# A change to a kernel

A Trainium2 kernel in raw Bass. Each change is traced through the code before it is run; then its result is given, and at the end why.

## The inputs

From the reference program:

~~~python
D_MODEL = 1024
BATCH = 1
SEQ = 256
DEPTH = 1
D_MIX = 512
N_BRANCH = 3
GLA_HEADS = 4
GLA_DK = 64
GLA_DV = 128
GLA_RANK = 16
GLA_TAU = 16.0
GLA_CHUNK = 64
POOL_WINDOWS = (2, 4, 8, 16)
POOL_GROUPS = 4
POOL_GC = D_MIX // POOL_GROUPS
MOBA_HEADS = 8
MOBA_DH = D_MIX // MOBA_HEADS
MOBA_BLOCK = 256
MOBA_TOPK = 3
MOBA_QBLOCK = 128
D_FF = -(-8 * D_MODEL // (3 * 256)) * 256
EPS = 1e-6
NEG = -1e30
IN_SIZES = (GLA_HEADS * GLA_DK, GLA_HEADS * GLA_DK, GLA_HEADS * GLA_DV, GLA_RANK,
            GLA_HEADS * GLA_DV, D_MIX, D_MIX, D_MIX, D_MIX, N_BRANCH * D_MODEL)
D_IN = sum(IN_SIZES)
D_FF_2 = 2816
HEAD_DIM = 64
NSA_HEADS = 8
NSA_KV_GROUPS = 2
NSA_HPG = NSA_HEADS // NSA_KV_GROUPS
CMP_BLOCK = 32
CMP_STRIDE = 16
CMP_HIDDEN = 256
SEL_BLOCK = 64
SEL_TOP_N = 16
SEL_Q_BLOCK = 64
WINDOW = 512
WIN_Q_BLOCK = 128
FOX_HEADS = 8
FOX_Q_BLOCK = 128
MEM_LEN = 256
MEM_HEADS = 4
MEM_HEAD_DIM = D_MODEL // MEM_HEADS
NUM_BUCKETS = 32
MAX_DISTANCE = 128
RMS_EPS = 1e-6
def setup_inputs(seed=0):
    out = dict(first_inputs(seed))
    for name, value in second_inputs(seed + 1).items():
        if name != "x":
            out[name + "_2"] = value
    return out
def setup_inputs(seed=0):
    import zlib
    import numpy as np
    out = dict(_drawn_inputs(seed))
    spreads = {}
    factors = {'gla_b_g': 2.933,
     'ffn1_norm_2': 8.0,
     'mix_norm_2': 8.0,
     'cmp_pos_k_2': 8.0,
     'cmp_pos_v_2': 3.42,
     'mem_q_norm_2': 8.0,
     'mem_kv_norm_2': 8.0,
     'ffn2_norm_2': 23.991,
     'final_norm_2': 8.378}
    for name, (base, spread) in spreads.items():
        noise = np.random.default_rng([zlib.crc32(name.encode()), seed]).standard_normal(out[name].shape)
        drawn = base * np.exp(spread * noise) if base else spread * noise
        out[name] = __import__('jax').numpy.asarray(drawn.astype(out[name].dtype))
    for name, factor in factors.items():
        out[name] = (out[name] * factor).astype(out[name].dtype)
    return out
~~~

## The kernel

This version passes the check below. Parts that the changes do not touch are left out, as marked.

~~~python
import itertools
from contextlib import ExitStack
import numpy as np
import concourse.bass as bass
from concourse import mybir
F32 = mybir.dt.float32
F32R = mybir.dt.float32r
U8 = mybir.dt.uint8
ALU = mybir.AluOpType
ACT = mybir.ActivationFunctionType
AX = mybir.AxisListType.X
NEG = -1e30
EPS = 1e-6
T = 256
D = 1024
# ... lines 16 to 23 left out
    return np.concatenate([np.arange(a, b) for a, b in spans])
def weight_chunks():
# ... lines 26 to 44 left out
    def memory(n):
# ... lines 46 to 72 left out
    units, chunks, at, held = [], {}, 0, []
# ... lines 74 to 88 left out
MASKS = [1, 2, 4, 8, 16, 32, 64]
C_ID, C_CM, C_INV, C_ROW, C_RST = 0, 128, 512, 576, 577
C_ALL = 577 + 256
def constants():
    f = np.float32
    c = np.zeros((128, C_ALL), f)
# ... lines 95 to 101 stand in the diff
    c[:, C_RST:C_RST + 256] = (np.arange(256) % 64 != 0)
    t = np.arange(128)
    s = t[:, None]
    masks = [(s // (2 * m) == t // (2 * m)) & (s % (2 * m) < m) & (t % (2 * m) >= m) for m in MASKS]
    masks = np.stack(masks + [s == t], 1).astype(np.uint8).reshape(128, 8 * 128)
    slope = (2.0 ** (-8.0 * (np.arange(8) + 1) / 8)).astype(f)
    parts = []
    for qb in range(2):
# ... lines 110 to 112 left out
        parts.append(np.where(k <= tq, b, NEG).astype(f).reshape(128, -1))
    alibi = np.concatenate(parts, 1)
    hot = np.zeros((33, 512), f)
    dist = 255 - np.arange(512)
    n = np.maximum(dist, 0)
    large = 16 + (np.log(np.maximum(n, 1).astype(f) / f(16)) / f(np.log(8.0)) * f(16)).astype(np.int32)
# ... lines 119 to 128 stand in the diff
    COLS[_n] = (sum(w for _, w in COLS.values()), _w)
N_COLS = sum(w for _, w in COLS.values())
class Signal:
    counting = True
    def __init__(self, sem):
        self.sem, self.n, self.value = sem, 0, {}
    def did(self, *key):
        self.n += 1
        if Signal.counting:
            self.value[key] = self.n
        assert self.value[key] == self.n, (self.sem.name, key)
        return self.sem, 1
    def at(self, *key):
        return self.sem, self.value.get(key, 0) if Signal.counting else self.value[key]
# ... lines 143 to 145 left out
    def at(self):
        return self.sem, 16 * self.times
class Line:
    def __init__(self, e):
        self.e, self.seen = e, {}
    def wait_ge(self, sem, value):
        if self.seen.get(sem.name, 0) < value:
            self.seen[sem.name] = value
            self.e.wait_ge(sem, value)
# ... lines 155 to 160 left out
class Banks:
    def __init__(self, tiles, full, out):
        self.tiles, self.sem_full, self.sem_out, self.where = tiles, full, out, {}
# ... lines 164 to 166 left out
    def take(self, ring, *key):
        first, n = (0, 4) if ring == "big" else (4, 4)
# ... lines 169 to 171 left out
        self.where[key] = (b, self.uses[b])
# ... lines 173 to 181 left out
    def filled(self, *key):
        return self.sem_full[self.where[key][0]], 1
    def out(self, *key):
        b, n = self.where.get(key, (4, 0))
        return self.sem_out[b], n
    def emptied(self, *key):
        return self.sem_out[self.where.get(key, (4, 0))[0]], 1
class Split:
    def __init__(self, hi, lo, first, ready, second=None):
        self.hi, self.lo, self.first, self.ready, self.second = hi, lo, first, ready, second
    def of(self, f, n):
        hi, lo, first = self.second if self.second and f >= 4 else (self.hi, self.lo, self.first)
# ... lines 194 to 205 left out
for _n in range(4):
    PRODUCTS[f"gg{_n}"] = ("a", "n3")
for _n in range(2):
    for _name, _of in (("br0", "gla"), ("br1", "pool"), ("br2", "yc"), ("wo", "mixed"), ("up1", "ofox"), ("up0", "onsa"),
                       ("mo", "y"), ("co", "co"), ("f0dn", "f0"), ("f1dn", "f1"), ("f2dn", "f2")):
        PRODUCTS[f"{_name}{_n}"] = ("a", _of)
for _n in range(11):
# ... lines 213 to 219 stand in the diff
for _i in (3, 5, 6):
    STEPS[f"first{_i}"], STEPS[f"second{_i}"] = 2, 3 if _i == 5 else 4
for _i in range(3):
    for _n in range(11):
        STEPS[f"turn{_i}_{_n}"] = 3
THEN = {"fox": ("sel", 0), "sel": ("win", 2)}
def order(chunks, n_units):
    left, split = {}, [0]
# ... lines 228 to 246 left out
    def do(name):
        yield "do", name, 0, 0
# ... lines 249 to 300 left out
    moba = False
    for n in range(6):
        yield from product(f"gt{n}")
        if not moba and "gla" not in left:
            spawn("pool")
            spawn("moba")
            moba = True
# ... lines 308 to 327 left out
    for c in range(11):
        yield from product(f"f1gu{c}", {0: {2: lambda: do("put_by")}, 3: {1: lambda: do("mixer2")}}.get(c, {}))
        spawn(f"turn1_{c}")
        if c == 4:
            spawn("rel")
    yield from product("f1dn0", {10: drain})
# ... lines 334 to 340 stand in the diff
    spawn("gf_tokens")
    spawn("decay")
    for name in ("vf", "kf"):
        yield from product(name)
    spawn("fox")
# ... lines 346 to 351 left out
    yield from drain("fox")
# ... lines 353 to 355 left out
    yield from drain("cmp", "sel", "win")
# ... lines 357 to 376 left out
def build(nc, io):
    with ExitStack() as ctx:
# ... lines 379 to 385 left out
            def new(self, name, shape, dt=F32, off=None):
                size = (int(np.prod(shape[1:])) * (1 if dt == U8 else 4) + 31) // 32 * 32
                o = self.off if off is None else off
                if off is None:
                    self.off += size
                assert max(self.off, o + size) <= limit, (name, self.off - limit)
                return nc.alloc_sbuf_tensor_at(self.tag + name, shape, dt, offset=o)
# ... lines 393 to 403 left out
        cst = fix.new("cst", [128, C_ALL])
# ... lines 405 to 451 left out
        alibi = m1.new("alibi", [128, 8 * 384], off=r2 + 16384)
# ... lines 453 to 466 left out
        xrow = ff.new("xrow", [128, 2, 512], off=late)
        assert ff.off <= late
        m2 = Region("m2_", arena)
# ... lines 470 to 476 stand in the diff
        PT2 = m2.new("PT", [128, 16, 128])
        w1_off = m2.off
        w1 = [m2.new(f"w1{i}", [128, 16, 256], off=w1_off + 16384 * i) for i in range(2)]
        y2 = m2.new("y", [128, 2, D])
        P0 = m2.new("P0", [128, 8, 128], off=m2.off)
# ... lines 482 to 487 stand in the diff
        ksw = m2.new("ksw", [128, 2, T])
        vsw = m2.new("vsw", [128, 2, 256])
        rel = m2.new("rel", [128, 8 * 384])
        R = [m2.new(f"R{i}", [128, 16, 32]) for i in range(2)]
        w2k = m2.new("w2k", [128, 2, 128])
        w2v = m2.new("w2v", [128, 2, 64])
        gel = [m2.new(f"gel{i}", [128, 2, 30], off=whi[1][i].manual_sbuf_range[1]) for i in range(2)]
        Pc = m2.new("Pc", [128, 2, 8, 16], off=m2.off)
# ... lines 496 to 503 left out
        fx = m2.new("fx", [128, 3, 256], off=onsa.manual_sbuf_range[0])
        quarter = [m2.new(f"quarter{i}", [128, 256], off=onsa.manual_sbuf_range[0] + 3072 * (1 - i)) for i in range(2)]
        folding = m2.new("folding", [128, 32], off=whi[1][2].manual_sbuf_range[1])
        hot = m2.new("hot", [128, 512], off=onsa.manual_sbuf_range[0])
# ... lines 508 to 513 stand in the diff
        oT_hi = cm.new("oT_hi", [128, 8, T], F32R)
        oT_lo = cm.new("oT_lo", [128, 8, T], F32R)
        cm.off += 8192
        cqT = cm.new("cqT", [128, 8, T])
# ... lines 518 to 528 left out
        def bcast(ap, n):
            return bass.AP(tensor=ap.tensor, offset=ap.offset, ap=[[0, 128], [1, n]])
# ... lines 531 to 533 left out
        ps = Banks(banks, [sem(f"bank{i}_full") for i in range(8)], [sem(f"bank{i}_out") for i in range(8)])
# ... lines 535 to 537 left out
        def signal(name):
            signals.append(Signal(sem(name)))
            return signals[-1]
# ... lines 541 to 545 left out
        gated = signal("gates_mixed")
        silu, hid_v, hid_h, hid_l = (signal(n) for n in ("ffn_silu", "ffn_product", "ffn_upper", "ffn_lower"))
        rms_v = signal("rms_product")
        gla_a, gla_v = signal("gla_activations"), signal("gla_elementwise")
        pool_g, pool_v = signal("pool_windows"), signal("pool_difference")
# ... lines 551 to 563 stand in the diff
        units, chunks, _ = unit_plan()
        plan = list(order(chunks, len(units)))
        ends = {name: chunks[name][-1] for name in chunks}
        loaded = {u: PRODUCTS[name][0] != "a" for name in chunks for u in chunks[name]}
        def slot(ws, u):
            return ws[loaded[u]][u % NSPL]
        class Norm:
# ... lines 571 to 574 left out
            def wide(self, p=128, n=2):
# ... lines 576 to 619 left out
        def score_pairs(name, qb):
            lower, upper = ((0, 2, 4, 6), (1, 3, 5, 7)) if name in ("moba", "fox") else ((0, 1, 2, 3), (4, 5, 6, 7))
            if qb == 0:
                return [((0, lower), (1, upper))]
            return [((0, lower[:2]), (1, upper[:2])), ((2, lower[2:]), (3, upper[2:]))]
# ... lines 625 to 630 left out
        PB2 = {"moba": ((P01, Pb1), (PT01, PT1)), "fox": ((P0f, Pb2), (PT0f, PT2)), "sel": ((P0, Pb2), (PcT, PT2)), "win": ((P0, Pb2), (PcT, PT2))}
        FEATURES = {"moba": "yc", "fox": "ofox", "win": "onsa"}
        def stat_of(name, what, qb):
# ... lines 634 to 641 stand in the diff
            going = {}
            for what, name, j, u in plan:
                if what == "split":
                    if split:
                        split(u)
                elif what == "unit":
                    if unit:
                        unit(name, j, u)
                elif what == "end":
                    if name in (end or {}):
                        end[name]()
                elif what == "do":
                    if name in (do or {}):
                        do[name]()
                elif name in (tasks or {}):
                    if name not in going:
                        going[name] = tasks[name]()
                    next(going[name], None)
            for name, task in going.items():
                assert next(task, "over") == "over", name
        def tensor(q):
            e = q.e
            ps.restart()
            def unit(name, j, u):
# ... lines 666 to 676 left out
                first, last = j == 0, j == len(ids) - 1
                if u < NFIRST:
                    for k in range(kt):
                        q.wait_ge(*xs.ready(k0 + k))
                        q.wait_ge(*w_lo.at(u, k))
                        for f in range(n // 128):
                            o = out[f // 2][:, 256 * (f % 2):256 * (f % 2) + 256]
                            c = slice(128 * f, 128 * f + 128)
                            e.matmul(o, hi[:, k, c], xs.h(k0 + k), start=first and k == 0 and f % 2 == 0, stop=False,
                                     skip_group_check=True)
                            e.matmul(o, lo[:, k, c], xs.h(k0 + k), start=False, stop=False, skip_group_check=True)
                            r = e.matmul(o, hi[:, k, c], xs.l(k0 + k), start=False, stop=last and k == kt - 1,
                                         skip_group_check=True)
                    r.then_inc(*used.did(u))
                    return
                for k in range(kt):
                    q.wait_ge(*xs.ready(k0 + k))
# ... lines 694 to 705 left out
                elif kind == "b":
                    for f in range(n // 128):
                        o = out[f // 2][:, 256 * (f % 2):256 * (f % 2) + 256]
                        c = slice(128 * f, 128 * f + 128)
                        for k in range(kt):
                            e.matmul(o, hi[:, k, c], xs.h(k0 + k), start=first and k == 0 and f % 2 == 0, stop=False,
                                     skip_group_check=True)
                            e.matmul(o, lo[:, k, c], xs.h(k0 + k), start=False, stop=False, skip_group_check=True)
                            r = e.matmul(o, hi[:, k, c], xs.l(k0 + k), start=False, stop=last and k == kt - 1,
                                         skip_group_check=True)
# ... lines 716 to 761 left out
            def rest(i):
                for _ in range(gaps(i)):
                    yield
                across(i)
            def gla():
# ... lines 767 to 776 left out
                for pr in range(2):
                    for _ in range(4):
                        yield
                    for pair in range(4):
                        ss = [ps.take("small", "gla_level", 2 * pr + par, pair) for par in range(2)]
                        for par in range(2):
                            q.wait_ge(*ps.empty("gla_level", 2 * pr + par, pair))
                        q.wait_ge(*gla_v.at("scaled", pr, pair // 2))
                        for i in range(4):
                            lv, w = 2 * pair + i // 2, slice(128 * (i % 2), 128 * (i % 2) + 128)
                            for par in range(2):
                                pa = slice(64 * par, 64 * par + 64)
# ... lines 789 to 791 left out
                                if i == 3:
                                    r.then_inc(*ps.filled("gla_level", 2 * pr + par, pair))
                        if pair < 3:
                            yield
                    for par in range(2):
                        pa, h = slice(64 * par, 64 * par + 64), 2 * pr + par
# ... lines 798 to 821 left out
            def pool():
                for _ in range(4):
                    yield
                for g in range(0, 4, 2):
                    s = ps.take("small", "x", "pool", g // 2)
                    q.wait_ge(*ps.empty("x", "pool", g // 2))
                    q.wait_ge(*land["wpl"].at())
                    q.wait_ge(*pool_g.at("edges"))
                    q.wait_ge(*pool_v.at(3))
# ... lines 831 to 837 stand in the diff
                    q.wait_ge(*ps.empty(name, "scores", qb, g))
# ... lines 839 to 857 stand in the diff
                    for i, (h, k) in enumerate(blocks(qb)[b:b + 4]):
                        r = e.transpose(s[:, 128 * i:128 * i + 128], Ps[qb][:, h, 128 * k:128 * k + 128], ident)
                    r.then_inc(*ps.filled(name, "turned", qb, b))
                def values(qb):
# ... lines 862 to 865 left out
                    q.wait_ge(*values_ready)
                    for f in range(4):
                        for k in range(qb + 1):
                            for half_ in range(2):
                                h = 2 * f + half_
                                r = e.matmul(s[64 * half_:64 * half_ + 64, 128 * f:128 * f + 128], value(h, k),
                                             PTs[qb][:, h * (qb + 1) + k, :], start=f == 0 and k == 0, stop=k == qb,
                                             skip_group_check=True, tile_position=(0, 64 * half_))
# ... lines 874 to 899 left out
            def moba():
                for _ in range(3):
                    yield
                def score(o, h, qb, L):
                    pa = slice(64 * (h % 2), 64 * (h % 2) + 64)
                    return e.matmul(o, mq[pa, h // 2, 128 * qb:128 * qb + 128], mk[pa, h // 2, 0:L], start=True, stop=True)
                yield from together("moba", score, lambda h, k: mv[:, k, 64 * h:64 * h + 64],
                                     [ps.out("mq", 1), ps.out("mk", 1)], ps.out("mv", 1))
# ... lines 908 to 920 stand in the diff
                    q.wait_ge(*ps.empty("cmp1", i))
                    q.wait_ge(*land[f"w1{i}"].at())
                    q.wait_ge(*kv_v.at("rows", i))
# ... lines 924 to 960 left out
                ss = [ps.take("small", "cmp", "scores", i) for i in range(2)]
# ... lines 962 to 964 left out
                q.wait_ge(*ps.out("qn", 1))
                for ti in range(4):
                    for qb, n in enumerate((7, 15)):
                        for g in range(2):
                            pa = slice(64 * g, 64 * g + 64)
# ... lines 970 to 1000 left out
            def selected(w, name):
                def score(o, h, qb, L):
                    pa, ti = tile_of(h)
# ... lines 1004 to 1007 left out
            def rel_bias():
# ... lines 1009 to 1018 left out
                q.wait_ge(*land["hot"].at())
                q.wait_ge(*land["tbl"].at())
                q.wait_ge(*tbl_v.at("masked"))
                e.matmul(s[0:8, :], tbl[0:33, :], hot[0:33, :], start=True, stop=True).then_inc(*ps.filled("table"))
                for _ in range(6):
                    yield
            def memory():
# ... lines 1026 to 1038 left out
            def mem_head(h):
                s = ps.take("small", "mem", "scores", h)
                q.wait_ge(*ps.empty("mem", "scores", h))
# ... lines 1042 to 1047 left out
                r.then_inc(*ps.filled("mem", "scores", h))
# ... lines 1049 to 1051 left out
                q.wait_ge(*ps.empty("mem", "turned", h))
                q.wait_ge(*normed.at("mem", h))
                for i in range(4):
                    r = e.transpose(s[:, 128 * i:128 * i + 128], cP[:, i // 2, h, 128 * (i % 2):128 * (i % 2) + 128], ident)
                r.then_inc(*ps.filled("mem", "turned", h))
# ... lines 1057 to 1059 left out
                q.wait_ge(*ps.out("mem", "turned", h))
# ... lines 1061 to 1067 left out
            def first(i):
# ... lines 1069 to 1088 left out
            def new(i, n):
                for t in range(2):
                    q.wait_ge(*x_at(i, n, t))
                half(i, n)
            run(q, unit=unit,
                do={"begin": begin,
                    **{f"new{i}_{n}": lambda i=i, n=n: new(i, n) for i in (1, 2) for n in range(2)}},
                tasks={"gla": gla, "pool": pool, "moba": moba, "fox": fox, "cmp": cmp, "sel": lambda: selected(0, "sel"),
# ... lines 1097 to 1104 left out
        def scalar(q):
            e = q.e
            def split(u):
# ... lines 1108 to 1165 left out
            def out_rms(i, name, n):
                ss = small("all", 4, "rms", i, "ss")
# ... lines 1168 to 1228 left out
            def decay():
                bf = cols[0:8, COLS["mix_b_forget_2"][0]:COLS["mix_b_forget_2"][0] + 1]
                for i in range(2):
                    q.wait_ge(*land[f"rel{i}"].at())
                q.wait_ge(*ps.out("gf", 0))
                e.activation(fx[0:8, 0, :], gfT[0:8, :], ACT.Abs, bias=bf).then_inc(*fox_a.did("abs"))
                q.wait_ge(*fox_a.at("abs"))
                q.wait_ge(*fox_v.at("min"))
                e.activation(fx[0:8, 0, :], fx[0:8, 0, :], ACT.Exp, scale=-1.0).then_inc(*fox_a.did("exp"))
                q.wait_ge(*fox_a.at("exp"))
                e.activation(fx[0:8, 0, :], fx[0:8, 0, :], ACT.Ln, bias=1.0).then_inc(*fox_a.did("ln"))
            def together(name):
                Ps, PTs = PB2[name]
                def softmax_of(qb, heads, *key):
                    nm, total = stat_of(name, "minus", qb), stat_of(name, "sums", qb)
                    q.wait_ge(*peak.at(name, *key))
                    for h in heads:
                        P = Ps[qb][:, h, 0:128 * (qb + 1)]
                        r = e.activation(P, P, ACT.Exp, bias=nm[:, h:h + 1], accum_out=total[:, h:h + 1])
                    r.then_inc(*expd.did(name, *key))
                def copied(qb, b):
                    q.wait_ge(*ps.full(name, "turned", qb, b))
                    e.activation(PTs[qb][:, b:b + 4, :], ps.tile(name, "turned", qb, b)[:, :].rearrange("p (i t) -> p i t", i=4),
                                 ACT.Copy).then_inc(*ps.emptied(name, "turned", qb, b))
                def upper_of(qb):
                    if name in FEATURES:
                        w = slice(128 * qb, 128 * qb + 128)
                        if name == "win":
                            src = onsa[:, :, w]
                            q.wait_ge(*ps.out("win", "values", qb))
                        else:
                            src = ps.tile(name, "values", qb)[:, :].rearrange("p (f t) -> p f t", f=4)
                            q.wait_ge(*ps.full(name, "values", qb))
                        hi, _ = parts[FEATURES[name]].of(0, 4)
                        e.activation(hi[:, :, w], src, ACT.Copy).then_inc(*x_hi.did(FEATURES[name], qb))
                yield
                softmax_of(0, range(8), 0)
                yield
                softmax_of(1, score_heads(name, 0), 1, 0)
                yield
                softmax_of(1, score_heads(name, 1), 1, 1)
                yield
                if name == "moba":
                    yield
                copied(0, 0)
                yield
                yield
                upper_of(0)
                copied(1, 0)
                yield
                copied(1, 8)
                yield
                yield
                upper_of(1)
# ... lines 1283 to 1321 left out
                s, mx, total = ps.tile("mem", "scores", h), small("m2", 2, "mem", "peak", h), small("m2", 2, "mem", "sums", h)
# ... lines 1323 to 1330 left out
                e.activation(cPT[:, h, :, :], ps.tile("mem", "turned", h)[:, :].rearrange("p (i t) -> p i t", i=4),
                             ACT.Copy).then_inc(*ps.emptied("mem", "turned", h))
# ... lines 1333 to 1347 left out
            def new(i, n):
                half(i, n)
                if n:
                    for n in range(2):
                        for t in range(2):
                            q.wait_ge(*x_at(i, n, t))
                        squares(i, n)
# ... lines 1355 to 1396 left out
            run(q, split=split, end=ended,
# ... lines 1398 to 1401 left out
                tasks={"gla": gla, "pool": pool, "moba": moba, "fox": lambda: together("fox"), "decay": once(decay), "cmp": cmp, "sel": lambda: together("sel"), "win": lambda: together("win"), "memory": memory,
# ... lines 1403 to 1407 left out
        def vector(q):
            e = q.e
            def split(u):
# ... lines 1411 to 1456 left out
            def rest(i):
                root_sum(i)
                for _ in range(before_root(i)):
                    yield
                rstd(norms[i].r, 2, "all", i)
                diagonal(i)
                for _ in range(gaps(i) - before_root(i)):
                    yield
                across(i)
# ... lines 1466 to 1514 left out
            def sum_of(i):
                ss, s2, r = (small("all", n, "rms", i, w) for n, w in ((4, "ss"), (2, "s2"), (2, "r")))
# ... lines 1517 to 1541 left out
            def turn(i, c):
# ... lines 1543 to 1549 left out
                e.tensor_tensor(hid_lo[:, 2 * c:2 * c + 2, :], h, hid_hi[:, 2 * c:2 * c + 2, :].bitcast(F32),
                                ALU.subtract).then_inc(*hid_l.did(i, c))
            def gla():
# ... lines 1553 to 1563 left out
                e.tensor_tensor(lmn[:, :, :], lmn[:, :, :], lab[:, :, :], ALU.subtract).then_inc(*gla_v.did("logs"))
                q.wait_ge(*gla_v.at("logs"))
                q.wait_ge(*land["cst"].at())
# ... lines 1567 to 1590 left out
                e.tensor_tensor(lE[:, 7, :, 0:64], two.to_broadcast([128, 2, 64]), b[:, :, 0:64],
                                ALU.subtract).then_inc(*gla_v.did("levels"))
                for _ in range(2):
                    yield
                for pr in range(2):
                    q.wait_ge(*gla_a.at("decay", pr))
# ... lines 1597 to 1611 left out
                    for pair in range(4):
                        for i in range(2):
                            for h in range(2 * pr, 2 * pr + 2):
                                if i:
                                    q.wait_ge(*gla_v.at("level", h, 2 * pair))
                                elif pair:
                                    q.wait_ge(*ps.out("gla_level", h, pair - 1))
                                q.wait_ge(*ps.full("gla_level", h, pair))
                                e.copy_predicated(
                                    acc[:, 0:2, h, :], msk[:, 2 * pair + i, :].unsqueeze(1).to_broadcast([128, 2, 128]),
                                    ps.tile("gla_level", h, pair)[:, 256 * i:256 * i + 256].rearrange("p (j t) -> p j t", j=2)
                                    ).then_inc(*(ps.emptied("gla_level", h, pair) if i else gla_v.did("level", h, 2 * pair)))
# ... lines 1624 to 1628 left out
                for j in range(2):
# ... lines 1630 to 1633 left out
                    q.wait_ge(*root.at("gla", j))
# ... lines 1635 to 1641 left out
            def pool():
                yield
                q.wait_ge(*pool_g.at("windows"))
                for g in range(4):
                    e.scalar_tensor_tensor(out=pp[:, g, :], in0=(t1, t2)[g % 2][:, g, 16:272], scalar=1.0 / (2 << g),
                                           in1=pu[:, g, 16:272], op0=ALU.mult, op1=ALU.subtract).then_inc(*pool_v.did(g))
# ... lines 1648 to 1652 left out
            def moba():
                for _ in range(3):
                    yield
                yield from together("moba", [land["alibi"].at(), ps.full("x", "gla", 1)])
            def decay():
                bf = cols[0:8, COLS["mix_b_forget_2"][0]:COLS["mix_b_forget_2"][0] + 1]
                q.wait_ge(*fox_a.at("abs"))
# ... lines 1660 to 1673 stand in the diff
                    L = 128 * (qb + 1)
                    mx, nm = stat_of(name, "peak", qb), stat_of(name, "minus", qb)
                    for g, heads in score_pairs(name, qb)[n]:
# ... lines 1677 to 1689 left out
                def normalise(qb, n, part, *key):
# ... lines 1691 to 1709 left out
                    e.tensor_tensor(P, P, by.unsqueeze(by.ndim).to_broadcast(list(P.shape)), ALU.mult).then_inc(*normed.did(name, *key))
# ... lines 1711 to 1714 left out
                def result(qb):
# ... lines 1716 to 1718 left out
                    if name in ("sel", "win"):
                        q.wait_ge(*(ps.out("sel", "values", qb) if name == "win" else ps.out("cmp", "values", qb)))
# ... lines 1721 to 1723 left out
                def lower_of(qb, src, signal_, first_):
# ... lines 1725 to 1729 left out
                    e.tensor_tensor(lo[:, :, w], src, hi[:, :, w].bitcast(F32), ALU.subtract).then_inc(*signal_)
# ... lines 1731 to 1763 left out
            def cmp():
# ... lines 1765 to 1775 left out
                for g in range(2):
                    pa = slice(64 * g, 64 * g + 64)
# ... lines 1778 to 1780 left out
                for i in range(2):
                    q.wait_ge(*land[f"rel{i}"].at())
                for qb, n in enumerate((7, 15)):
                    o, L = (0, 128) if qb == 0 else (1024, 256)
# ... lines 1785 to 1787 left out
                        s = ps.tile("cmp", "scores", i)[:, 64 * qb:64 * qb + 64].rearrange("p (h c) -> p h c", h=4)[:, :, 0:n]
# ... lines 1789 to 1797 left out
                    e.tensor_tensor(P, P, spread(mx, n), ALU.subtract).then_inc(*peak.did("cmp", qb))
                yield
                for qb, n in enumerate((7, 15)):
# ... lines 1801 to 1808 left out
                    if qb == 0:
                        q.wait_ge(*nsa_v.at("gate", "cmp", 0))
                        q.wait_ge(*land["cst"].at())
                        e.tensor_scalar(cc, cc, cst[:, C_ROW:C_ROW + 1], None, ALU.mult).then_inc(*nsa_v.did("first rows"))
                    q.wait_ge(*(nsa_v.at("gate", "cmp", 1) if qb else nsa_v.at("first rows")))
                    P = Pc[:, qb, :, 0:n]
                    e.tensor_tensor(P, P, spread(cc, n), ALU.mult).then_inc(*normed.did("cmp", qb))
# ... lines 1816 to 1819 left out
                                      ps.tile("cmp", "turned", qb, i)[0:n, :].rearrange("p (h t) -> p h t", h=4)
# ... lines 1821 to 1824 left out
                                  ps.tile("cmp", "values", qb)[:, :].rearrange("p (f t) -> p f t", f=4)
# ... lines 1826 to 1836 left out
            def rel_bias():
# ... lines 1838 to 1846 left out
            def memory():
# ... lines 1848 to 1862 left out
            def rows_of(i, swapped):
# ... lines 1864 to 1868 left out
                for g in range(2):
                    half_ = 1 - g if swapped else g
                    pa = slice(64 * half_, 64 * half_ + 64)
# ... lines 1872 to 1881 left out
            def mem_head(h):
                mx, total, rec = (small("m2", 2, "mem", w, h) for w in ("peak", "sums", "inverse"))
                q.wait_ge(*ps.full("mem", "scores", h))
                e.tensor_reduce(mx, ps.tile("mem", "scores", h)[:, :].rearrange("p (i t) -> p i t", i=2), AX,
                                ALU.max).then_inc(*mem_v.did("max", h))
# ... lines 1887 to 1890 left out
                e.reciprocal(rec, total).then_inc(*ps.emptied("mem", "scores", h))
                q.wait_ge(*ps.out("mem", "scores", h))
                e.tensor_tensor(cP[:, :, h, :], cP[:, :, h, :], spread(rec, 256), ALU.mult).then_inc(*normed.did("mem", h))
# ... lines 1894 to 1896 left out
            def first(i):
# ... lines 1898 to 1903 left out
            def end_first():
                yield
                for t in range(2):
                    q.wait_ge(*x_at(7, 0, t))
                    q.wait_ge(*land["row3"].at())
                    e.tensor_tensor(xrow[:, t, :], x[:, t, 0:512], row[:, 0:512], ALU.mult).then_inc(*end_v.did("first", t))
# ... lines 1910 to 1963 left out
            run(q, split=split, end=ended,
                do={"begin": begin, **{f"quarter0_{n}": lambda n=n: lower("n0", 2 * n, 2, norms[0].name) for n in range(4)},
# ... lines 1966 to 1968 left out
                tasks={"gla": gla, "pool": pool, "moba": moba, "fox": fox, "decay": once(decay), "cmp": cmp, "sel": lambda: selected(0, "sel"), "win": lambda: selected(1, "win"), "rel": rel_bias, "memory": memory,
# ... lines 1970 to 1974 left out
        def gpsimd(q):
# ... lines 1976 to 1982 left out
            def rest(i):
                q.wait_ge(*sums.at(i))
                power(norms[i].r, norms[i].s2, 2, 1.0 / D, "all", i)
                for _ in range(gaps(i)):
                    yield
# ... lines 1988 to 1992 left out
            def memory():
# ... lines 1994 to 1996 left out
            def gla():
# ... lines 1998 to 2003 left out
            def pool():
# ... lines 2005 to 2020 left out
                q.wait_ge(*land["cst"].at())
# ... lines 2022 to 2028 left out
                q.wait_ge(*pool_v.at(3))
                for g in range(4):
                    r = e.tensor_tensor(pp[:, g, 0:16], inv[:, 16 * g:16 * g + 16], pu[:, g, 16:32], ALU.subtract)
# ... lines 2032 to 2044 stand in the diff
            e = q.e
            def load(name, out, in_):
                e.dma_start(out, in_).then_inc(land[name].sem, 16)
# ... lines 2048 to 2052 left out
            def split(u):
                q.wait_ge(*w_lo.at(u, len(pieces(u)) - 1))
                fetch(u + NRAW)
            def moba():
                q.wait_ge(*ps.out("x", "gla", 1))
                q.wait_ge(*ps.out("x", "gla", 0))
# ... lines 2059 to 2065 left out
            def row2():
                x_is_new(1)
                load("row2", row[:, :], bcast(io["norm_ffn_post"], D))
            def mixer2():
                q.wait_ge(*land["ck_out"].at())
                q.wait_ge(*land["cv_out"].at())
                for i, n in enumerate(("cmp_pos_k_2", "cmp_pos_v_2")):
                    load(f"pos{i}", ps_nat[0:16, i, :], io[n].rearrange("a (i r) d -> (a i) (r d)", r=2))
                load("hot", hot[0:33, :], io["c_hot"])
                load("tbl", tbl[0:32, :], io["rel_bias_table_2"])
# ... lines 2076 to 2084 stand in the diff
                load("scr", scr, Xr[0:8, :])
                for _ in range(3):
                    yield
                q.wait_ge(*land["scr"].at())
                load("wide", wide, bcast(scr, 4096))
                for _ in range(3):
                    yield
                q.wait_ge(*land["wide"].at())
                for qb in range(2):
                    L = 128 * (qb + 1)
                    src = bass.AP(tensor=wide.tensor, offset=255 - 128 * qb, ap=[[4095, 128], [512, 8], [1, L]])
                    load(f"rel{qb}", rel[:, (0, 1024)[qb]:(1024, 3072)[qb]].rearrange("p (h k) -> p h k", h=8), src)
            def across_halves():
# ... lines 2098 to 2102 left out
            def load_w1():
# ... lines 2104 to 2110 left out
            def memory():
                q.wait_ge(*ps.out("moba", "values", 1))
# ... lines 2113 to 2116 left out
            def put_by():
# ... lines 2118 to 2125 left out
            def recall():
                for qb in range(2):
                    q.wait_ge(*ps.out("fox", "values", qb))
                q.wait_ge(*land["ck_out"].at())
                load("ck", ckT_back[:, :, :].rearrange("p f t -> p (f t)"), kept_ck)
                q.wait_ge(*land["cv_out"].at())
                load("cv", cv_back[:, :, :].rearrange("p k d -> p (k d)"), kept_cv)
            def late_constants():
# ... lines 2134 to 2138 left out
            def row3():
# ... lines 2140 to 2149 left out
            for i in range(4):
# ... lines 2151 to 2155 left out
                for c, sem in enumerate((land["raw0"].sem, s_raw[0])):
                    src = bass.AP(tensor=io["wflat"].tensor, offset=off + n * c, ap=[[2 * n, 128], [1, n]])
                    e.dma_start(raw[0][:, n * c:n * c + n], src).then_inc(sem, 16)
            for t in range(2):
# ... lines 2160 to 2168 stand in the diff
        Signal.counting = False
        for s in signals:
            s.n = 0
# ... lines 2172 to 2213 left out
def kernel(**inputs):
# ... lines 2215 to 2218 left out
    io = {n[3:]: nc.dram_tensor(n, a.shape, mybir.dt.from_np(a.dtype), kind="ExternalInput").ap()
          for n, a in arrays.items()}
    io["out"] = nc.dram_tensor("out", (1, T, D), F32, kind="ExternalOutput").ap()
# ... lines 2222 to 2224 left out
~~~

## The check

Each version is built for the chip and then run in the instruction-level simulator with its race detector on. The run must end, and the outputs must be finite and agree with the reference within bounds. A version can fail by a data race, a semaphore race, a deadlock, NaN or inf, wrong values, a read of memory that it has not written, or a refusal by the build. The simulator fills memory that was never written with NaN and refuses most reads of bytes that still belong to an earlier tile. The race detector takes semaphore waits and drains, with what follows from them, as order. Queue order serves between TensorE's matmuls and transposes, except in the row-tile case below; on another engine it does not order a compute instruction's write after an earlier compute instruction's read, whatever the distance. It also counts as data races, when nothing orders them, two engines on one PSUM bank and 32-partition quadrant, reads included; two matmuls from different row tiles of one tiling mode into one bank and quadrant; and two Pool instructions in which different Q7 cores both read or both write the same 16 partitions, the cores being counted from each operand's start partition. A wait on an engine's compute instruction covers its earlier compute instructions. Most reads of SBUF or PSUM bytes last written under another tensor's name are refused, padding included.

## Change 1, to the kernel above

~~~diff
--- before.py
+++ after.py
@@ -95,7 +95,6 @@
     c[:, C_ID:C_ID + 128] = np.eye(128, dtype=f)
     q = np.arange(128)[:, None]
     c[:, C_CM:C_CM + 128] = np.where(np.arange(128)[None] <= q, 0, NEG)
-    c[:, C_CM + 128:C_CM + 384] = np.where(np.arange(256)[None] <= q + 128, 0, NEG)
     for g in range(4):
         c[:, C_INV + 16 * g:C_INV + 16 * g + 16] = 1.0 / np.minimum(np.arange(16) + 1, 2 << g).astype(f)
     c[:, C_ROW] = (np.arange(128) >= 31)
@@ -119,10 +118,7 @@
     bucket = np.where(n < 16, n, np.minimum(large, 31))
     for u in range(512):
         hot[bucket[u] if dist[u] >= 0 else 32, u] = 1
-    sel = np.zeros((8, 8, 128), f)
-    for h in range(8):
-        sel[h, h] = -1
-    return {"c_cst": c, "c_masks": masks, "c_alibi": alibi, "c_hot": hot, "c_sel": sel.reshape(8, 1024)}
+    return {"c_cst": c, "c_masks": masks, "c_alibi": alibi, "c_hot": hot}
 COLS = {}
 for _n, _w in (("norm_mix_pre", 8), ("norm_ffn_pre", 8), ("pool_scale", 4), ("gla_b_g", 2), ("ffn1_norm_2", 8),
                ("mix_norm_2", 8), ("mem_q_norm_2", 8), ("mem_kv_norm_2", 8), ("ffn2_norm_2", 8), ("mix_b_forget_2", 1)):
@@ -213,7 +209,7 @@
     for _name, _of in (("f0", "n1"), ("f1", "n2"), ("f2", "n6")):
         PRODUCTS[f"{_name}gu{_n}"] = ("b", _of)
 NORMS = ("norm_mix_pre", "norm_ffn_pre", "ffn1_norm_2", "mix_norm_2", "mem_kv_norm_2", "mem_q_norm_2", "ffn2_norm_2")
-STEPS = {"gla": 26, "pool": 5, "moba": 14, "fox": 10, "decay": 1, "cmp": 11, "sel": 10, "win": 10, "mixed_first": 3, "mixed_second": 2, "rel": 8, "memory": 16, "w1": 13,
+STEPS = {"gla": 26, "pool": 5, "moba": 14, "fox": 10, "decay": 4, "cmp": 11, "sel": 10, "win": 10, "mixed_first": 3, "mixed_second": 2, "rel": 8, "memory": 16, "w1": 13,
          "gf_tokens": 2, "y_first": 1, "y_second": 1, **{f"mem{h}": 4 for h in range(4)}, "end_first": 2}
 for _i in range(7):
     STEPS[f"rest{_i}"] = 4
@@ -334,7 +330,6 @@
     spawn("first3")
     yield from product("f1dn1")
     yield from drain()
-    yield from do("sel_in")
     spawn("w1")
     yield from product("qf", {1: at_once("second3")})
     yield from product("gf")
@@ -470,7 +465,7 @@
         ck_off = m2.off
         qf, kf = m2.new("qf", [128, 4, T]), m2.new("kf", [128, 4, T])
         vf = m2.new("vf", [128, 2, 512])
-        sel = m2.new("sel", [128, 8, 128])
+        dec0 = m2.new("dec0", [128, 8, 128])
         ckT_back = m2.new("ckT", [128, 8, T], off=ck_off)
         cv_back = m2.new("cv", [128, 2, D], off=ck_off + 8192)
         Pb2 = m2.new("Pb", [128, 8, T])
@@ -482,6 +477,7 @@
         ytmp = m2.new("ytmp", [128, 2, 512])
         PcT = m2.new("PcT", [128, 8, 128])
         gg = m2.new("gg", [128, 2, 2048])
+        dec = m2.new("dec", [128, 8, T], off=gg.manual_sbuf_range[0])
         u_hi, u_lo = m2.new("u_hi", [128, 8, T], F32R), m2.new("u_lo", [128, 8, T], F32R)
         P0f, PT0f = (m2.new(n, [128, 8, 128], off=u.manual_sbuf_range[0]) for n, u in (("P0f", u_hi), ("PT0f", u_lo)))
         qn = m2.new("qn", [128, 4, T])
@@ -508,6 +504,7 @@
         tbl = m2.new("tbl", [128, 8])
         Xr = m2.new("Xr", [128, 512], off=onsa.manual_sbuf_range[0] + 2048)
         scr = nc.dram_tensor("scratch", [8, 512], F32).ap()
+        decays = nc.dram_tensor("decays", [8, T], F32).ap()
         wide = nc.dram_tensor("wide", [128, 4096], F32).ap()
         kept_ck, kept_cv = (nc.dram_tensor(n, [128, 2048], F32).ap() for n in ("kept_ck", "kept_cv"))
         cm = Region("cm_", arena + 16384)
@@ -551,13 +548,14 @@
         gr_a, gr_v, pu_z = signal("gate_silu"), signal("gate_scaled"), signal("pool_margin")
         peak, expd, recip = signal("row_peaks"), signal("row_exponentials"), signal("row_reciprocals")
         normed = signal("rows_normalised")
+        fox_g = signal("fox_biases")
         fox_a, fox_v, nsa_v, nsa_a = (signal(n) for n in ("fox_activations", "fox_decay", "nsa_small", "nsa_gelu"))
         tbl_v, kv_v, mem_v, mem_a = (signal(n) for n in ("table_row", "kv_scaled", "mem_small", "mem_exponentials"))
         end_v, end_a = signal("end_products"), signal("end_scaled")
         half_done = signal("last_product_first_tokens")
         land = {n: Landing(sem("l_" + n)) for n in (
             "raw0", "xT0", "xT1", "xT2", "xT3", "memT", "x0", "x1", "ident", "cst", "cols", "msk", "wg2", "wpl", "gnw", "row", "alibi", "row2", "pos0", "pos1", "hot",
-            "tbl", "w2k0", "w2k1", "w2v", "mem", "sel", "scr", "wide", "rel0", "rel1", "row3", "ck_out",
+            "tbl", "w2k0", "w2k1", "w2v", "mem", "decays", "dec", "scr", "wide", "rel0", "rel1", "row3", "ck_out",
             "cv_out", "ck", "cv")}
         land["kvx"] = Landing(sem("l_kvx"), 2)
         land.update({f"w1{i}": Landing(sem(f"l_w1{i}"), 4) for i in range(2)})
@@ -634,8 +632,7 @@
             return small("m1" if name == "moba" else "m2", 8, "attention", name, what, qb)
         def bias_of(name, qb, h):
             if name == "fox":
-                o, L = (0, 128) if qb == 0 else (128, 256)
-                return cst[:, C_CM + o:C_CM + o + L]
+                return (dec if qb else dec0)[:, h, :]
             o, L = (0, 128) if qb == 0 else (1024, 256)
             return (alibi if name == "moba" else rel)[:, o + L * h:o + L * h + L]
         def run(line, unit=None, split=None, end=None, do=None, tasks=None):
@@ -831,7 +828,7 @@
                     for i in range(2):
                         r = e.matmul(s[:, 256 * i:256 * i + 256], wpl[:, g + i, :], pp[:, g + i, :], start=True, stop=True)
                     r.then_inc(*ps.filled("x", "pool", g // 2))
-            def scores_of(name, pair, qb, score, ready, decay=None):
+            def scores_of(name, pair, qb, score, ready):
                 L = 128 * (qb + 1)
                 ss = [ps.take("small", name, "scores", qb, g) for g, _ in pair]
                 for g, _ in pair:
@@ -839,19 +836,15 @@
                 for w in ready:
                     q.wait_ge(*w)
                 heads = pair[0][1]
-                if decay:
-                    for s, (_, heads) in zip(ss, pair):
-                        for i, h in enumerate(heads):
-                            decay(s[:, i * L:i * L + L], h, L, i == 0)
                 for i in range(len(heads)):
                     for s, (g, heads) in zip(ss, pair):
                         r = score(s[:, i * L:i * L + L], heads[i], qb, L)
                         if i == len(heads) - 1:
                             r.then_inc(*ps.filled(name, "scores", qb, g))
-            def together(name, score, value, ready, values_ready, decay=None):
+            def together(name, score, value, ready, values_ready):
                 Ps, PTs = PB2[name]
                 def scores(qb, n):
-                    scores_of(name, score_pairs(name, qb)[n], qb, score, ready, decay)
+                    scores_of(name, score_pairs(name, qb)[n], qb, score, ready)
                 def turned_p(qb, b):
                     s = ps.take("small", name, "turned", qb, b)
                     q.wait_ge(*ps.empty(name, "turned", qb, b))
@@ -908,13 +901,9 @@
             def fox():
                 def score(o, h, qb, L):
                     pa = slice(64 * (h % 2), 64 * (h % 2) + 64)
-                    return e.matmul(o, qf[pa, h // 2, 128 * qb:128 * qb + 128], kf[pa, h // 2, 0:L], start=False, stop=True,
-                                    skip_group_check=True)
-                def decay(o, h, L, first):
-                    e.matmul(o, sel[0:8, h, :], fx[0:8, 2, 0:L], start=first, stop=False, skip_group_check=True)
+                    return e.matmul(o, qf[pa, h // 2, 128 * qb:128 * qb + 128], kf[pa, h // 2, 0:L], start=True, stop=True)
                 yield from together("fox", score, lambda h, k: vf[:, k, 64 * h:64 * h + 64],
-                                     [ps.out("qf", 1), ps.out("kf", 1), land["sel"].at(), fox_v.at("decay")],
-                                     ps.out("vf", 1), decay)
+                                     [ps.out("qf", 1), ps.out("kf", 1)], ps.out("vf", 1))
             def cmp():
                 def first_layer(i):
                     s = ps.take("small", "cmp1", i)
@@ -1660,14 +1649,14 @@
                 e.tensor_scalar(fx[0:8, 1, :], gfT[0:8, :], bf, 0.0, ALU.add, ALU.min).then_inc(*fox_v.did("min"))
                 q.wait_ge(*fox_a.at("ln"))
                 q.wait_ge(*fox_v.at("min"))
-                e.tensor_tensor(fx[0:8, 1, :], fx[0:8, 1, :], fx[0:8, 0, :], ALU.subtract).then_inc(*fox_v.did("logs"))
+                e.tensor_tensor(fx[0:8, 1, :], fx[0:8, 0, :], fx[0:8, 1, :], ALU.subtract).then_inc(*fox_v.did("logs"))
                 q.wait_ge(*fox_v.at("logs"))
                 e.memset(fx[0:8, 0, :], 1.0).then_inc(*fox_v.did("ones"))
                 q.wait_ge(*fox_v.at("ones"))
                 e.tensor_tensor_scan(fx[0:8, 2, :], fx[0:8, 0, :], fx[0:8, 1, :], 0.0, ALU.mult,
                                      ALU.add).then_inc(*fox_v.did("decay"))
             def fox():
-                yield from together("fox", [land["ck_out"].at(), land["cv_out"].at()])
+                yield from together("fox", [land["ck_out"].at(), land["cv_out"].at(), fox_g.at("biases")])
             def together(name, ready):
                 Ps, PTs = PB2[name]
                 def peaks(qb, n, part, *key):
@@ -2032,13 +2021,21 @@
                 r.then_inc(*pool_g.did("edges"))
                 yield
                 yield
+            def decay():
+                for _ in range(2):
+                    yield
+                q.wait_ge(*land["dec"].at())
+                mask = cst[:, C_CM:C_CM + 128].unsqueeze(1).to_broadcast([128, 8, 128])
+                e.tensor_tensor(dec0[:, :, :], dec[:, :, 0:128], mask, ALU.add)
+                e.tensor_tensor(dec[:, :, 128:256], dec[:, :, 128:256], mask, ALU.add).then_inc(*fox_g.did("biases"))
+                yield
             def end():
                 for t in range(2):
                     q.wait_ge(*sums.at("end", t))
                     power(small("all", 1, "end", "r", t), small("all", 1, "end", "s2", t), 1, 1.0 / D, "all", "end", t)
             e.memset(expo[:, :], -0.5).then_inc(*expo_set.did())
             run(q, do={"sum0": lambda: rms(0), "sum1": lambda: rms(1), "end": end},
-                tasks={"gla": gla, "pool": pool, "memory": memory, "rest0": lambda: rest(0), "rest1": lambda: rest(1),
+                tasks={"gla": gla, "pool": pool, "decay": decay, "memory": memory, "rest0": lambda: rest(0), "rest1": lambda: rest(1),
                        "rest2": lambda: rest(2), "second3": lambda: second(3), "second5": lambda: second(5),
                        "second6": lambda: second(6)})
         def sync(q):
@@ -2076,9 +2073,15 @@
                 for i in range(2):
                     load(f"w2k{i}", w2k[:, :, 64 * i:64 * i + 64], io["cmp_k_w2_2"].rearrange("a (k p) d -> p (a k) d", p=128))
                 load("w2v", w2v[:, :, :], io["cmp_v_w2_2"].rearrange("a (k p) d -> p (a k) d", p=128))
-            def sel_in():
+            def decay():
+                yield
+                q.wait_ge(*fox_v.at("decay"))
+                load("decays", decays, fx[0:8, 2, :])
+                yield
                 q.wait_ge(*used.at(ends["f1dn1"]))
-                load("sel", sel[0:8, :, :], io["c_sel"].rearrange("k (h i) -> k h i", h=8))
+                q.wait_ge(*land["decays"].at())
+                load("dec", dec[:, :, :].rearrange("p h k -> p (h k)"), bcast(decays, 8 * T))
+                yield
             def rel_bias():
                 yield
                 q.wait_ge(*ps.out("table"))
@@ -2160,9 +2163,9 @@
                 load(f"x{t}", x[:, t, :], xin[:, t, :])
             load("wg2", wg2[0:16, :], io["gla_w_g2"].rearrange("a r c -> (a r) c"))
             load("ident", cst[:, 0:128], io["c_cst"][:, 0:128])
-            run(q, split=split, do={"late_constants": late_constants, "row2": row2, "mixer2": mixer2, "sel_in": sel_in, "row3": row3, "put_by": put_by, "recall": recall,
+            run(q, split=split, do={"late_constants": late_constants, "row2": row2, "mixer2": mixer2, "row3": row3, "put_by": put_by, "recall": recall,
                             "end": end},
-                tasks={"memory": memory, "moba": moba, "rel": rel_bias, "cmp": across_halves, "w1": load_w1})
+                tasks={"memory": memory, "moba": moba, "rel": rel_bias, "decay": decay, "cmp": across_halves, "w1": load_w1})
         Signal.counting = True
         for program in (tensor, scalar, vector, gpsimd, sync):
             program(Line(Silent()))
~~~

### Trace

1. The hunks in order.
 - `constants`: the mask columns `C_CM+128:C_CM+384` are no longer filled, and `c_sel` goes.
 - `STEPS["decay"]` goes from 1 to 4, and the `sel_in` do-item goes.
 - `sel` becomes `dec0` [128,8,128] at the same place. `dec` [128,8,256] is placed at `gg`'s offset.
 - New DRAM tensor `decays`, new signal `fox_g`, and landings `decays` and `dec` in place of `sel`.
 - `bias_of("fox")` returns `dec0` or `dec`.
 - Tensor: the decay matmuls go, and the fox score matmul takes `start=True`.
 - Vector: the `logs` subtraction is reversed, and fox also waits for `fox_g`.
 - Gpsimd: a new `decay` task adds the mask. Sync: a new `decay` task stores and broadcasts.

2. Arithmetic. Before, `sel` held -1 and multiplied the running sum of min - ln, giving -c. Now `fx[0:8, 0, :] - fx[0:8, 1, :]` is ln - min, so the scan gives -c directly. For qb 1, columns 0:128 are always allowed because k <= q + 128. Columns 128:256 need k - 128 <= q, which is the same 128-wide mask. `dec0` serves L = 128 and `dec[:, h, :]` serves L = 256, so the shapes match the old bias. The values agree.

3. Score matmuls. Do several heads with `start=True` in one bank damage each other? Each head is a single matmul with no later accumulation. The Trainium skill's PSUM page says that the first-matmul flag clears bits over the bank, not data, so finished columns stay. `score_pairs` for fox puts even heads in one bank and odd heads in another, so row tiles 0-63 and 64-127 do not share a bank. The removed waits, `land["sel"]` and `fox_v.at("decay")`, guarded only the operands of the removed matmul.

4. Task steps. Sync trip 1 yields. Trip 2 waits for `fox_v.at("decay")` and stores 8 x 256. Trip 3 waits for `used.at(ends["f1dn1"])` and for `decays`, then broadcasts 2048 floats to 128 partitions. Trip 4 ends. Gpsimd idles on trips 1 and 2, adds on trip 3 and ends on trip 4. With 4 steps both generators are over at the final assertion. `bcast(decays, 8 * T)` steps 1 over 2048 elements of an [8,256] tensor, so it is in bounds.

5. Gpsimd operands. Both additions have SBUF inputs and SBUF outputs, which is legal for that engine. The first carries no increment. The second's increment covers it, since a wait on an engine's compute instruction covers its earlier compute instructions. The first reads `dec` columns 0:128, and the second reads and writes 128:256, so they are disjoint. `land["cst"]` was already waited for on this engine in `pool`, so the mask is present.

6. Is `fx` overwritten while the store still reads it? The store lands before the `dec` load, whose landing gpsimd awaits before `fox_g`. Vector's fox waits for `fox_g`, and later work in that area that follows fox is ordered through this chain. This closes for writers that follow fox.

7. Who else owns the bytes of `dec`? `Region.new` advances `self.off` only when `off is None`. Starting at `w1_off = m2.off`: the two `w1` tiles are given offsets and do not advance. `y2` is 2 x 1024 x 4 = 8192 bytes. `P0` is placed at `m2.off` and does not advance. `ytmp` is 2 x 512 x 4 = 4096. `PcT` is 8 x 128 x 4 = 4096. So `gg` starts at `w1_off` + 16384. `w1[1]` has `off=w1_off + 16384 * i` with i = 1, also `w1_off` + 16384, and is 16 x 256 x 4 = 16384 bytes long. `dec` therefore covers the first 8192 bytes of `w1[1]` in every partition, that is `w1[1][:, 0:8, :]`.

8. Is `w1[1]` live when `dec` is written? The plan has `spawn("w1")` right after the drain behind `f1dn1`, before `product("qf", ...)`. `spawn("decay")` comes later, before `vf` and `kf`, and fox later still. The reader is `first_layer(i)` in tensor's `cmp`, which waits for `land[f"w1{i}"].at()`. The plan drains `cmp` only after `drain("fox")`. The kernel also gives fox its own `P0f` and `PT0f` at `u_hi` and `u_lo`, while sel and win use `P0` and `PcT`, which lie on `w1[0]`. That placement fits `w1` being live through fox.

9. Could the two uses be ordered? The sync `decay` task waits for `fox_v.at("decay")`, `used.at(ends["f1dn1"])` and `land["decays"]`. None of these is `land["w11"]` or a signal of the cmp1 matmuls. `load_w1` itself is left out (2104 to 2110), but the diff does not alter it, so it contains no wait for `fox_g` or `land["dec"]`. Could the shared issuing queue order them? The Trainium skill's DMA page states that two DMAs through the same engine are not ordered and that only a wait on the completion semaphore orders them. So the `w1[1]` writes and the `dec` write to the same bytes stand unordered, whichever is issued first. The one escape would be an existing wait in the unprinted loader that holds its i = 1 half until after fox. Nothing printed suggests it.

10. Which symptom comes first? If the writes happened to be ordered with `dec` later, the cmp1 matmul would read `w1[1]` bytes last written as `dec` (and by gpsimd's in-place addition), which the check refuses. If `w1` landed later, gpsimd would read foreign bytes. Before either read, the overlapping DMA writes already form a write-write conflict that nothing orders. The later `gg` writes are less urgent, as their producers are among the left-out lines.

11. Weighing. The arithmetic, PSUM use, step counts and operand rules close. The shared bytes of `dec` and `w1[1]` do not. The forecast is a data race between the `dec` broadcast and the `w1[1]` loads, with a refused read as second choice. The residual doubt is the unprinted body of `load_w1`.

Verdict before the run: it fails with a data race (chance of passing: 10 in 100).

### Result

The version failed with a data race.

~~~text
RaceCondition: Single-core race (core 0)
WRITE(m2_dec_148) without proper synchronization with prior op WRITE(m2_w11_142) that updates l_w11 to 16, but this WRITE only waited on l_w11 >= 0. Both are SDMA packets (numbered per (queue, engine) ring, over the whole run, in the order their producers registered them): prior is packets on HWDGE queue of SP (qSPDynamicHW) engines 0,1,2,3,4,5,6,7,8,9,10,11,12,13,14,15 (#269 on engine 0); current is packets on HWDGE queue of SP (qSPDynamicHW) engines 0,1,2,3,4,5,6,7,8,9,10,11,12,13,14,15 (#273 on engine 0): same ring (engine 0), but no packet from #269 up to (not including) #273 carries DMB o [cut]
Prior Instruction I-707 :  SP DMACopy out=[dt.float32@m2_w11_142_set:[[4096, 128], [256, 4], [1, 256]]] in=[dt.float32@in_cmp_v_w1_2_set:[[256, 128], [32768, 4], [1, 256]]] queue=qSPDynamicHW mode=Copy oob_is_err=True cce_op=AluOpType.bypass single_packet=False ant_dge_precooked=True  update:S[l_w11]+=16
Current Instruction I-715 :  SP DMACopy wait:S[l_decays]>=16 out=[dt.float32@m2_dec_148_set:[[2048, 128], [1, 2048]]] in=[dt.float32@decays_set:[[0, 128], [1, 2048]]] queue=qSPDynamicHW mode=Copy oob_is_err=True cce_op=AluOpType.bypass single_packet=False ant_dge_precooked=True  update:S[l_dec]+=16
~~~

## Trying a fix

Step 9 found this unordered pair: prior I-707 fills `m2_w11_142`, updating `l_w11`; current I-715 writes `m2_dec_148`, waiting only on `l_decays` (the message is cut after "DMB o"). `dec` needs bytes idle until fox's bias reads: `PT2`, which fox first fills after those reads.

~~~diff
--- before.py
+++ after.py
@@ -478,5 +478,5 @@
         PcT = m2.new("PcT", [128, 8, 128])
         gg = m2.new("gg", [128, 2, 2048])
-        dec = m2.new("dec", [128, 8, T], off=gg.manual_sbuf_range[0])
+        dec = m2.new("dec", [128, 8, T], off=PT2.manual_sbuf_range[0])
         u_hi, u_lo = m2.new("u_hi", [128, 8, T], F32R), m2.new("u_lo", [128, 8, T], F32R)
         P0f, PT0f = (m2.new(n, [128, 8, 128], off=u.manual_sbuf_range[0]) for n, u in (("P0f", u_hi), ("PT0f", u_lo)))
~~~

`PT2` and `dec` both hold 8192 bytes per partition, and `PT2` ends where `w1[0]` begins. Blocks 2h and 2h+1 overlay only head h's bias; their copies follow its peaks, exponentials and transposes through waits. The load still waits for `f1dn1`, likely the last reader of the older bytes there. Remaining risks are an unprinted tenant of `PT2` before fox, and a deadlock among the new trips that the race hid; both look smaller than the cure. Chance of passing: 77 in 100.

The patched version passed the check.

The pass confirms that the patch cures the fault: `dec` now shares its bytes with `PT2`, and the whole change stays. It shows no unprinted tenant colliding there and no deadlock, though it was not run on a chip. "Waiting only on `l_decays`" holds for the instruction's own wait; sync waits before it for `fox_v.at("decay")` and `used.at(ends["f1dn1"])`. The `f1dn1` forecast guessed at left-out lines. The claim that the copies into `PT2` follow fox's bias reads also rested in part on left-out lines: the bias additions and the wait that puts the transposes after the exponentials are not printed.

## Why change 1 failed

The deciding rule is the Trainium skill's DMA page: a queue does not order one DMA's write after an earlier DMA's write, even within a ring; a wait on the first one's completion semaphore does. Before the change, `sel` lay apart from `w1`, so its load needed no wait for the `w1` loads. By that page a chip has the same unordered writes, and either buffer may be corrupted; not run.

The trace in hindsight. The forecast was right. Step 7 decided it by adding the offsets, and step 9 by listing the waits of the `dec` load; both hold.

Step 9 rested on the left-out body of `load_w1`, and step 8 inferred that `w1` stays live. The message settles the first doubt: no wait in the loader put the `w1[1]` writes in order with `dec`. The refused read of step 10 came in no run. The patched version bears out the arithmetic and the step counts of steps 2 and 4.

To carry over. When a new buffer is placed by hand at another tile's offset, add up the region in bytes, including tiles with explicit offsets that do not advance it, and check that every other tenant of those bytes has its earlier writes and its last reads ordered before the new buffer's first write, or its next write ordered after the new buffer's last read. A wait for the landing alone is not enough while the landed data is still to be read.
